# A change to a kernel

A Trainium2 kernel in raw Bass. Each change is traced through the code before it is run; then its result is given, and at the end why.

## The inputs

From the reference program:

~~~python
D_MODEL = 1024
BATCH = 1
SEQ = 512
DEPTH = 1
BRANCH_WIDTH = D_MODEL
N_BRANCH = 3
EPS = 1e-6
NEG_INF = -1e30
FORCED = 1e4
LRU_WIDTH = BRANCH_WIDTH
LRU_BLOCKS = 8
LRU_BLOCK = LRU_WIDTH // LRU_BLOCKS
CONV_WIDTH = 4
LRU_C = 8.0
NSA_HEADS = 16
NSA_KV_HEADS = 4
NSA_GROUP = NSA_HEADS // NSA_KV_HEADS
NSA_HEAD_DIM = BRANCH_WIDTH // NSA_HEADS
NSA_WIDTH = NSA_HEADS * NSA_HEAD_DIM
CMP_BLOCK = 32
CMP_STRIDE = 16
CMP_HIDDEN = 256
SLC_BLOCK = 64
SLC_TOP_N = 8
SLC_Q_BLOCK = 64
WINDOW = 256
Q_BLOCK = 128
GLA_HEADS = 4
GLA_KEY_WIDTH = D_MODEL // 2
GLA_VALUE_WIDTH = BRANCH_WIDTH
GLA_DK = GLA_KEY_WIDTH // GLA_HEADS
GLA_DV = GLA_VALUE_WIDTH // GLA_HEADS
GLA_GATE_RANK = 16
GLA_TAU = 16.0
GLA_CHUNK = 32
REL_BUCKETS = 32
REL_MAX_EXACT = 16
REL_MAX_DIST = 128
D_FF = -(-8 * D_MODEL // (3 * 256)) * 256
IN_WIDTH = sum(IN_SIZES)
DEPTH_2 = 2
N_MIXERS = 2
SSD_D_INNER = 2 * D_MODEL
SSD_HEAD_DIM = 64
SSD_N_HEADS = SSD_D_INNER // SSD_HEAD_DIM
SSD_N_GROUPS = 4
def setup_inputs(seed=0):
    out = dict(first_inputs(seed))
    for name, value in second_inputs(seed + 1).items():
        if name != "x":
            out[name + "_2"] = value
    return out
def setup_inputs(seed=0):
    import zlib
    import numpy as np
    out = dict(_drawn_inputs(seed))
    spreads = {}
    factors = {'lru_b_gates': 8.0,
     'ssd_conv_b_2': 8.0,
     'ssd_d_2': 8.0,
     'ssd_norm_w_2': 8.0,
     'moe_b_router_group_2': 8.0,
     'moe_b_router_expert_2': 7.078}
    for name, (base, spread) in spreads.items():
        noise = np.random.default_rng([zlib.crc32(name.encode()), seed]).standard_normal(out[name].shape)
        drawn = base * np.exp(spread * noise) if base else spread * noise
        out[name] = jnp.asarray(drawn.astype(out[name].dtype))
    for name, factor in factors.items():
        out[name] = (out[name] * factor).astype(out[name].dtype)
    return out
~~~

## The kernel

This version passes the check below. Parts that the changes do not touch are left out, as marked.

~~~python
from contextlib import ExitStack, contextmanager
import numpy as np
import concourse.bass as bass
from concourse import mybir
from concourse.bass import ds
F32 = mybir.dt.float32
F32R = mybir.dt.float32r
I32 = mybir.dt.int32
U32 = mybir.dt.uint32
ALU = mybir.AluOpType
ACT = mybir.ActivationFunctionType
AX = mybir.AxisListType.X
P = 128
S = 512
TT = S // P
D = 1024
KD = D // P
EPS = 1e-6
NEG = -1e30
C_LRU_X, C_LRU_G, C_Q, C_KV = 0, 1024, 2048, 3072
# ... lines 21 to 29 left out
CW = 256
class Settle:
    def __init__(self, eng, sem, base=0):
        self.eng, self.sem, self.base, self.n = eng, sem, base, 0
# ... lines 34 to 39 left out
def stage(nc, *names, also=()):
    sems = [nc.alloc_semaphore(f"{n}_{nc.next_id()}") for n in names]
    with nc.Block() as block:
        yield block, sems
    for sem in RESTING:
        nc.release_semaphore(sem)
    sems = [*sems, *also]
    for sem in sems:
        nc.gpsimd.sem_clear(sem)
    RESTING[:] = sems
class Opening:
    def __init__(self, nc, K, loads, words=2 * KD * P, units=1, ahead=True):
        self.loads, self.loaded = loads, [nc.alloc_semaphore(f"opening_{nc.next_id()}") for _ in loads]
        self.nc, self.K, self.words, self.landed, self.ahead = nc, K, words, 16 * units, ahead
    def begin(self, sp, slots=slice(None)):
        for load, loaded in zip(self.loads[slots], self.loaded[slots]):
# ... lines 56 to 68 left out
    K.opening = loads and Opening(nc, K, **loads)
# ... lines 70 to 76 left out
def opening_gated(K, load, units=2):
# ... lines 78 to 93 left out
    yield dict(opening_rows(K, A.ssd_w_out_2[0]), ahead=False)
    yield opening_columns(K, A.attn_w_qkv_2[0].rearrange("(k p) m -> p k m", p=P), 0, CW)
    yield dict(opening_rows(K, A.attn_w_o_2[0]), ahead=False)
def constants(nc, K):
    K.ident = nc.alloc_sbuf_tensor("ident", [P, P], F32)
    K.vec = nc.alloc_sbuf_tensor("vec", [P, 2, P], F32)
    K.vec_rows = nc.alloc_sbuf_tensor("vec_rows", [P, 2, P], F32)
def vcol(K, name, i=0, n=1):
    half, at = K.col[name]
    return K.vec[:, half, at + i:at + i + n]
def to_channels(nc, K, src, dst, n, scale=None, residues=False, sort=False):
# ... lines 105 to 152 left out
def product(nc, out, a, b, kt, first=0, total=None):
# ... lines 154 to 171 left out
        sb = lambda part, dims: aligned(mem, nc, f"cut_{nc.next_id()}_{part}", dims, F32R)
# ... lines 173 to 188 left out
        self.tiles, self.load, self.multiply, self.evacuate, self.loads, self.bank = tiles, load, multiply, evacuate, loads, bank
# ... lines 190 to 195 left out
def tokens_jobs(nc, w, x, kt, at, evacuate, bank=None):
    half = kt // 2
    wide = lambda slot: slot.rearrange("p (k b) c -> p k (b c)", b=2)
    def multiply(second):
        first = half if second else 0
# ... lines 201 to 208 left out
def tokens_job(nc, x, kt, load, evacuate, rows=lambda t: slice(t * P, (t + 1) * P), bank=None):
# ... lines 210 to 228 left out
def project(nc, K, kt, jobs, passes=1, lead=(), beside=Beside(), begin=True, round_next=True):
# ... lines 230 to 236 left out
    first = 1 if lead else 0
# ... lines 238 to 265 left out
        cut = Cut(mem, K, nc, [P, 2, kt, CW])
# ... lines 267 to 336 left out
        self.nc, self.K, self.o = nc, K, o
# ... lines 338 to 348 left out
def project_model(nc, K, w, kt, x, tail, fresh=None, begin=True, row_scale=None, cut_at=None, slots=None):
# ... lines 350 to 452 left out
        last = nc.tensor.transpose(K.banks[:, (8 * t + k) * P:(8 * t + k + 1) * P], src[:, k * P:(k + 1) * P], K.ident[:, :])
# ... lines 454 to 461 left out
class ResidualTail:
    names = ("g_loaded", "squared", "meaned", "rooted", "inverted", "scaled", "added", "squared2", "meaned2", "rooted2", "inverted2", "normed",
             "turned", "rounded", "split")
    def __init__(self, mem, nc, K, g_row, g_next=None, term=None, junk=None):
        sb = lambda n, s: mem.enter_context(nc.sbuf_tensor(f"rn_{n}_{nc.next_id()}", s, F32))
        self.nc, self.K, self.g_row, self.g_next = nc, K, g_row, g_next
# ... lines 468 to 479 left out
    def scalar(self, act, done):
        g_loaded, squared, meaned, rooted, inverted, scaled, added, squared2, meaned2, rooted2, inverted2, normed, turned, rounded, split = self.sems
        nc, K, stat = self.nc, self.K, self.stat
        for step in range(TT + 3):
# ... lines 484 to 502 left out
            if 2 <= step < TT + 2:
                t = step - 2
                act.wait_ge(turned, t + 1)
                nc.scalar.activation(tile_columns(K.hT.hi, t), turned_tile(K, t), ACT.Copy).then_inc(rounded, 1)
    def vector(self, dve, done):
        g_loaded, squared, meaned, rooted, inverted, scaled, added, squared2, meaned2, rooted2, inverted2, normed, turned, rounded, split = self.sems
        nc, K, stat = self.nc, self.K, self.stat
        for step in range(TT + 3):
            if step < TT:
                t = step
                dve.wait_ge(squared, t + 1)
                nc.vector.tensor_scalar(stat[:, 0, 1, t:t + 1], stat[:, 0, 0, t:t + 1], 1.0 / D, EPS, ALU.mult, ALU.add).then_inc(meaned, 1)
# ... lines 515 to 526 left out
            if self.g_next is not None and 1 <= step <= TT:
                t = step - 1
                dve.wait_ge(squared2, t + 1)
                nc.vector.tensor_scalar(stat[:, 1, 1, t:t + 1], stat[:, 1, 0, t:t + 1], 1.0 / D, EPS, ALU.mult, ALU.add).then_inc(meaned2, 1)
# ... lines 531 to 535 left out
            if step >= 3:
                t = step - 3
                dve.wait_ge(rounded, t + 1)
                nc.vector.tensor_tensor(tile_columns(K.hT.lo, t), turned_tile(K, t), tile_columns(K.hT.hi, t).bitcast(F32), ALU.subtract).then_inc(split, 1)
    on_pool = None
    def tensor(self, pe):
        g_loaded, squared, meaned, rooted, inverted, scaled, added, squared2, meaned2, rooted2, inverted2, normed, turned, rounded, split = self.sems
        for t in range(TT):
# ... lines 544 to 546 left out
            if self.g_next is None:
                pe.wait_ge(added, t + 1)
                turn_tile(self.nc, self.K, self.K.x[:, t, :], t).then_inc(turned, 1)
            else:
                pe.wait_ge(normed, t + 1)
# ... lines 552 to 557 stand in the diff
        words = KD * (EG + NE)
        first = K.ahead_at - 3 * 4 * words
        at = lambda n, part, dtype: nc.alloc_sbuf_tensor_at(f"router{layer}_{part}", [P, KD, EG + NE], dtype, offset=first + 4 * n * words)
# ... lines 561 to 571 stand in the diff
        nc.gpsimd.tensor_copy(cut.hi[:, :, :], self.whole[:, :, :]).then_inc(self.rounded, 1)
        pool.wait_ge(self.rounded, 1)
        nc.gpsimd.tensor_tensor(cut.lo[:, :, :], self.whole[:, :, :], cut.hi[:, :, :].bitcast(F32), ALU.subtract).then_inc(self.is_split, 1)
    def logits(self, x, u):
# ... lines 576 to 580 left out
class LayerNormTail:
    names = ("g_loaded", "mixed", "centred", "squared", "varied", "rooted", "inverted", "shifted", "normed", "turned", "rounded", "split")
    def __init__(self, mem, nc, K, g_row, b_row, dst, sort=False, router=None):
        self.router, self.on_pool = router, router and router.split
        sb = lambda n, s: mem.enter_context(nc.sbuf_tensor(f"ln_{n}_{nc.next_id()}", s, F32))
        self.nc, self.K, self.g_row, self.b_row, self.dst, self.sort = nc, K, g_row, b_row, dst, sort
# ... lines 587 to 596 left out
        K = self.K
# ... lines 598 to 600 left out
    def vector(self, dve, done):
        g_loaded, mixed, centred, squared, varied, rooted, inverted, shifted, normed, turned, rounded, split = self.sems
        nc, K = self.nc, self.K
        for step in range(TT + 3):
            if step < TT:
# ... lines 606 to 608 left out
                nc.vector.tensor_scalar(self.mean[:, t:t + 1], self.total[:, t:t + 1], -1.0 / D, None, ALU.mult).then_inc(centred, 1)
            if 1 <= step <= TT:
                t = step - 1
                dve.wait_ge(squared, t + 1)
                nc.vector.tensor_scalar(self.var[:, t:t + 1], self.square[:, t:t + 1], 1.0 / D, LN_EPS, ALU.mult, ALU.add).then_inc(varied, 1)
# ... lines 614 to 623 left out
            if step >= 3 and isinstance(self.dst, Pair):
                t = step - 3
                dve.wait_ge(rounded, t + 1)
# ... lines 627 to 634 left out
    def scalar(self, act, done):
        g_loaded, mixed, centred, squared, varied, rooted, inverted, shifted, normed, turned, rounded, split = self.sems
        nc, K = self.nc, self.K
        for step in range(TT + 2):
# ... lines 639 to 642 left out
            if step < TT:
# ... lines 644 to 647 left out
                nc.scalar.activation(self.junk[:, :], K.x[:, t, :], ACT.Square, bias=self.mean[:, t:t + 1], accum_out=self.square[:, t:t + 1]).then_inc(squared, 1)
            if 2 <= step < TT + 2 and self.dst is not None:
# ... lines 650 to 655 left out
                last.then_inc(rounded, 1)
    def tensor(self, pe):
# ... lines 658 to 664 left out
        if self.router:
            pe.wait_ge(self.router.is_split, 1)
# ... lines 667 to 678 left out
class RecurrentUnit(Beside):
# ... lines 680 to 684 left out
        sb = lambda n, shape: mem.enter_context(nc.sbuf_tensor(f"lru_{n}", shape, F32))
        self.nc, self.K, self.A, self.xa, self.wg, self.gi, self.y = nc, K, A, xa, wg, gi, y
# ... lines 687 to 706 left out
    def scalar_before(self, act, c):
        nc, K, sp8, u = self.nc, self.K, self.sp8, self.u
        if c == 0:
            act.wait_ge(self.on("zeroed"), 1)
            for n in range(KD):
                nc.scalar.activation(self.xc[:, n, :], self.xa[:, n, 0:S], ACT.Identity, scale=vcol(K, "conv_w", n),
                                     bias=vcol(K, "conv_b", n)).then_inc(self.on("opened"), 1)
# ... lines 714 to 722 left out
    def scalar_after(self, act, c):
        nc, K, sp8, r = self.nc, self.K, self.sp8, self.r
        if c in (1, 2):
            for j in range((c - 1) * KD, c * KD):
                act.wait_ge(self.on("gate_products"), j + 1)
                nc.scalar.activation((r if c == 1 else self.gi)[:, j % KD, :], K.bank[self.BANKS[j % 4]], ACT.Sigmoid,
                                     bias=vcol(K, "lru_b", j)).then_inc(self.on("gated"), 1)
# ... lines 730 to 751 left out
        nc, K, xa, xc = self.nc, self.K, self.xa, self.xc
# ... lines 753 to 801 left out
GW = 640
N_CMP = 31
HD = 64
def entry(nc, K, A):
    rows = K.vec_rows
# ... lines 807 to 811 left out
    K.col = {}
    for half, group in enumerate(parts):
# ... lines 814 to 817 left out
    K.bias_rows = nc.dram_tensor("bias_rows", (16, GW), F32, kind="Internal").ap()
    oh_dram = nc.inline_tensor(rel_bias_constants(), name="bucket_onehot").ap()
    cuts = ((0, S), (S, GW))
    with ExitStack() as mem:
        sb = lambda n, s: mem.enter_context(nc.sbuf_tensor(f"in_{n}", s, F32))
        oh, table, bias = sb("bucket_oh", [33, GW]), sb("rel_table33", [33, 16]), sb("bias_sb", [16, GW])
        h, junk, stat = sb("h", [P, TT, D]), sb("sq", [P, 2, D]), sb("stat", [P, 3, TT])
        with stage(nc, "loaded", "table_loaded", "zeroed", "table_set", "ident_set", "vec_turned", "biased", "copied", "bias_stored",
# ... lines 826 to 844 left out
            def _(pool):
# ... lines 846 to 848 left out
                nc.gpsimd.affine_select(out=K.ident[:, :], in_=K.ident[:, :], compare_op=ALU.not_equal, fill=1.0,
                                        base=0, pattern=[[-1, P]], channel_multiplier=1).then_inc(ident_set, 1)
# ... lines 851 to 916 left out
class CompressionTables(Beside):
    J = 16
    HJ = J // 2
    def __init__(self, nc, K, A, w, spare, offset):
        self.nc, self.K, self.A, self.w = nc, K, A, w
        J, HJ, NC16 = self.J, self.HJ, S // 16
        def at(name, shape, dtype=F32):
# ... lines 924 to 928 left out
        last = at("w1", [P, HJ, 256])
        first = by_unit(K.x[:, :, :].rearrange("p t d -> p (t d)"))
# ... lines 931 to 935 left out
        self.cut = Names()
        self.cut.hi, self.cut.lo = at("cut_hi", [P, KD, LR.stop], F32R), at("cut_lo", [P, KD, LR.stop], F32R)
# ... lines 938 to 943 left out
        A, w = self.A, self.w
# ... lines 945 to 947 left out
        for kind in range(2):
# ... lines 949 to 952 left out
def compressed_and_gates(nc, K, A, src, kcT, vc, gate, bias, T):
    J, HJ, NC16 = T.J, T.HJ, S // 16
    w1, w2, pos, offsets, withpos, hid, cut = T.w1, T.w2, T.pos, T.offsets, T.withpos, T.hid, T.cut
    with stage(nc, "turned", "vec_step", "moved", "added", "products", "acted", "outputs", "stored", "bias_loaded",
# ... lines 957 to 965 left out
        def _(pool):
# ... lines 967 to 969 left out
            nc.gpsimd.affine_select(out=T.far[:, :], in_=T.far[:, :], compare_op=ALU.is_gt, fill=NEG, base=1 - P,
                                    pattern=[[1, P]], channel_multiplier=1).then_inc(far_set, 1)
# ... lines 972 to 1056 left out
        sb = lambda n, s: mem.enter_context(nc.sbuf_tensor(n, s, F32))
# ... lines 1058 to 1081 left out
        bias = sb("nsa_bias", [P, 2, 8, S + P])
# ... lines 1083 to 1111 left out
        sb = lambda n, s: mem.enter_context(nc.sbuf_tensor(f"at_{n}", s, F32))
# ... lines 1113 to 1305 left out
        before, after, whole = self.factors[:, 0], self.factors[:, 1], self.factors[:, 2, :, :, 0]
# ... lines 1307 to 1335 left out
        sb = lambda n, s: mem.enter_context(nc.sbuf_tensor(f"gla_{n}", s, F32))
# ... lines 1337 to 1349 left out
        project(nc, K, KD, jobs, beside=AcrossChunks(nc, qt, ke, decay, factors, q_from_start, k_to_end, q_last, k_first), round_next=False)
# ... lines 1351 to 1512 left out
        sb = lambda n, shape: mem.enter_context(nc.sbuf_tensor(f"glak_{n}", shape, F32))
        self.nc, self.K, self.A, self.qt, self.kt, self.ke, self.decay = nc, K, A, qt, kt, ke, decay
# ... lines 1515 to 1530 left out
        nc, K, b, e, la = self.nc, self.K, self.b, self.e, self.la
# ... lines 1532 to 1554 left out
        nc, K, b, e, la = self.nc, self.K, self.b, self.e, self.la
# ... lines 1556 to 1584 left out
def gated(nc, K, tiles, load, n_loads, x_gate, x_value, func, combine, n_combine, fresh=None):
# ... lines 1586 to 1588 left out
        cut = Cut(mem, K, nc, [P, 2, 2, KD, P])
# ... lines 1590 to 1714 left out
SG, SE, SP, SN = 4, 8, 64, 128
# ... lines 1716 to 1720 left out
        sb = lambda n, s: mem.enter_context(nc.sbuf_tensor(f"dt_{n}", s, F32))
        vec = sb("vec", [SH, 4])
        cut = Pair(mem, nc, "dt_cut", [P, KD, SH])
        e, dt, ecs, keep = (K.raw[0:SH, i * S:(i + 1) * S] for i in range(4))
        wdt = K.raw[:, 4 * S:4 * S + KD * SH].rearrange("p (k h) -> p k h", h=SH)
        bank = lambda k: K.bank[2 + k % RING]
# ... lines 1727 to 1800 left out
class Convolution(Beside):
# ... lines 1802 to 1804 left out
        self.nc, self.K, self.xbc, self.acc = nc, K, xbc, acc
        self.n_tiles = xbc.shape[1]
    def scalar_before(self, act, c):
# ... lines 1808 to 1812 left out
        for q in range(self.GROUP):
            n = c * self.GROUP + q
            self.nc.scalar.activation(self.acc[:, q, :], self.xbc[:, n, 0:S], ACT.Identity, scale=vcol(self.K, "ssd_conv_w", n),
                                      bias=vcol(self.K, "ssd_conv_b", n)).then_inc(opened, 1)
# ... lines 1817 to 1840 left out
        sb = lambda n, s: mem.enter_context(nc.sbuf_tensor(f"ssd_{n}", s, F32))
# ... lines 1842 to 1868 left out
def ssd_scan(nc, K, A, xbc, xtok, z, rows, yT):
    UNITS = [(t, g) for t in range(TT) for g in range(SG)]
    N = len(UNITS)
    GWID = SE * SP
    LAST = TT - 1
    with ExitStack() as mem:
        sb = lambda n, s: mem.enter_context(nc.sbuf_tensor(f"scan_{n}", s, F32))
# ... lines 1876 to 1887 left out
        with stage(nc, "loaded", "masked", "eps_set", "walled", "spread", "exped", "mixed", "scaled", "skipped", "produced", "decayed", "offset", "inner_added",
# ... lines 1889 to 1897 left out
            def _(pool):
# ... lines 1899 to 1901 left out
                nc.gpsimd.affine_select(out=far[:, :], in_=far[:, :], compare_op=ALU.is_ge, fill=-NEG, base=0,
                                        pattern=[[1, P]], channel_multiplier=-1).then_inc(masked, 1)
# ... lines 1904 to 1978 left out
            def channel_tiles(part, u):
                t, g = UNITS[u]
                first = g * (GWID // P)
                return part.homes[first // KD][:, first % KD:first % KD + GWID // P, t * P:(t + 1) * P]
            @block.scalar
            def _(act):
                def exponentials(u):
# ... lines 1986 to 1992 left out
                    for e in range(SE):
                        last = nc.scalar.activation(dec[:, u % 2, e, :], spread_bank[:, e * P:(e + 1) * P], ACT.Exp, scale=-1.0,
                                                    bias=rows[:, 0, t, g * SE + e:g * SE + e + 1])
                    last.then_inc(exped, 1)
                def normalize(u):
# ... lines 1998 to 2003 left out
                    nc.scalar.activation(ss[:, 1, u:u + 1], ss[:, 0, u:u + 1], ACT.Ln, scale=1.0 / GWID, bias=eps[:, :]).then_inc(logged, 1)
# ... lines 2005 to 2008 left out
                def round_high(u):
                    act.wait_ge(turned, u + 1)
                    nc.scalar.activation(channel_tiles(yT.hi, u), turn_banks[u % 2].rearrange("p (k j) -> p k j", j=P), ACT.Copy).then_inc(rounded, 1)
# ... lines 2012 to 2020 left out
            def _(dve):
# ... lines 2022 to 2024 left out
                def gather(u):
# ... lines 2026 to 2035 left out
                    nc.vector.tensor_tensor(heads(y), heads(off_bank[:, :]), per_head(rows[:, 3, t, heads_of(g)]), ALU.mult).then_inc(offset, 1)
# ... lines 2037 to 2040 left out
                    dve.wait_ge(offset, u - SG + 1)
                    dve.wait_ge(inner_added, u - SG + 1)
                    nc.vector.tensor_tensor(y, y, skip[:, :], ALU.add).then_inc(summed, 1)
                def split_low(u):
                    dve.wait_ge(rounded, u + 1)
# ... lines 2046 to 2049 left out
                nc.vector.tensor_copy(one[:, :], K.ident[:, :]).then_inc(walled, 1)
# ... lines 2051 to 2057 left out
EG, EE, NE = 4, 8, 32
HID = 512
KH = HID // P
ER = 64
MORE = S // ER - 1
NOV = 16
NB = NE + NOV
# ... lines 2065 to 2067 left out
ABSENT = 8 * S
# ... lines 2069 to 2073 left out
class ExpertSlots:
    WORDS = 6 * WN
    def __init__(self, nc, K, A, layer):
        self.base = nc.sbuf_base
# ... lines 2078 to 2083 left out
        self.loaded = [[nc.alloc_semaphore(f"w_loaded{layer}_{s}_{which}") for which in range(3)] for s in range(3)]
# ... lines 2085 to 2088 left out
def moe(nc, K, A, layer, tail):
    with ExitStack() as mem:
        sb = lambda n, s, dt=F32: mem.enter_context(nc.sbuf_tensor(f"moe{layer}_{n}", s, dt))
        at = nc.sbuf_base
        assert at == K.slots.base
        sb("slots", [P, K.slots.WORDS])
# ... lines 2095 to 2102 stand in the diff
        K.picked = [nc.alloc_semaphore(f"picked{layer}_{n}") for n in range(2 * TT)]
        picked = nc.alloc_sbuf_tensor_at(f"picked{layer}", [P, 2, TT, D], F32, offset=at)
        K.tail_junk = nc.alloc_sbuf_tensor_at(f"tail_junk{layer}", [P, D], F32, offset=at + 4 * 2 * TT * D)
        K.w_loaded = K.slots.loaded
# ... lines 2107 to 2117 stand in the diff
        iota_r, first_row, steps = sb("iota_r", [P, 2 * ER]), sb("first_row", [P, NE]), sb("steps", [P, MORE])
        g4, e4 = sb("g4", [P, TT, 3, EG]), sb("e4", [P, TT, EG])
        el, cand = sb("el", [P, TT, NE]), sb("cand", [P, TT, NE])
        oh = sb("oh", [P, 3, TT, NE])
# ... lines 2122 to 2127 left out
        beyond, half = sb("beyond", [P, 1]), sb("half", [P, 1])
        absent = sb("absent", [P, NB])
        row, block_of = sb("row", [P, 2, TT], U32), sb("block", [P, 2, TT], U32)
        row_oh, block_oh = sb("row_oh", [P, 2, TT, 2 * ER]), sb("block_oh", [P, 2, TT, NB])
        MX, EX, SM, GI, GW1, M1, I1, M2, I2, DN, T1, T2 = range(12)
        col = lambda i: st[:, i, :]
        wide = lambda i, n: st[:, i, :].unsqueeze(2).broadcast_to([P, TT, n])
        first_rank, first_oh = sb("first_rank", [P, TT, FIRST]), sb("first_oh", [P, TT, FIRST, ER])
# ... lines 2136 to 2156 stand in the diff
                nc.gpsimd.memset(ones[:, :], 1.0).then_inc(made, 1)
                pool.wait_ge(made, 2)
                nc.gpsimd.affine_select(out=before[:, :], in_=before[:, :], compare_op=ALU.is_gt, fill=0.0, base=0,
# ... lines 2160 to 2169 stand in the diff
                    nc.gpsimd.memset(y[:, s, :], 0.0).then_inc(cleared, 1)
                nc.gpsimd.memset(to[:, :], ABSENT).then_inc(cleared, 1)
                pool.wait_ge(cleared, 3)
                for s in range(2):
                    store_rows(nc, K, y, to, s)
            @block.tensor
            def _(pe):
# ... lines 2177 to 2182 left out
                def turn(e):
                    for k in range(KD):
                        for half, rows in halves:
                            last = nc.tensor.matmul(turned_bank[e][rows, k * ER:(k + 1) * ER], token_rows[rows, e, k:HID:KD], K.ident[rows, rows],
                                                    start=True, stop=True)
                    return last
                pe.wait_ge(biased, 1)
# ... lines 2190 to 2196 stand in the diff
                    for b in range(t + 1):
                        nc.tensor.matmul(K.bank[1][:, t * NE:(t + 1) * NE], (before if b == t else ones)[:, :], oh[:, 2, b, :],
                                         start=(b == 0), stop=(b == t))
                for b in range(TT):
                    last = nc.tensor.matmul(K.bank[1][:, TT * NE:(TT + 1) * NE], ones[:, :], oh[:, 2, b, :], start=(b == 0), stop=(b == TT - 1))
                last.then_inc(counted, 1)
                keep_running(nc, K, 6)
                pe.wait_ge(dealt, 1)
                gather(0, range(TT)).then_inc(first_gathered, 1)
                gather(1, range(1))
                pe.wait_ge(rows_kept, 1)
                turn(0).then_inc(first_turned, 1)
                gather(1, range(1, 2))
                pe.wait_ge(first_kept, 1)
# ... lines 2211 to 2216 left out
                last.then_inc(first_gate_up, 1)
                gather(1, range(2, TT)).then_inc(first_gathered, 1)
                pe.wait_ge(placed, 1)
                for n in range(2 * TT):
                    last = nc.tensor.matmul(K.bank[2][:, 0:NB], row_oh[:, n // TT, n % TT, :], block_oh[:, n // TT, n % TT, :],
                                            start=(n == 0), stop=(n == 2 * TT - 1))
# ... lines 2223 to 2236 stand in the diff
                    act.wait_ge(first_turned, e + 1)
                    nc.scalar.activation(xT[:, e, :], turned_bank[e], ACT.Copy).then_inc(first_kept, 1)
            @block.vector
            def _(dve):
                done = Settle(dve, vec_step)
                def first_equal(values, best, iota, n, scratch, index, out):
                    shape = [P, TT, n]
                    done(nc.vector.tensor_tensor(scratch, values, wide(best, n), ALU.is_equal))
                    done(nc.vector.tensor_scalar(scratch, scratch, -FAR_INDEX, FAR_INDEX, ALU.mult, ALU.add))
                    done(nc.vector.tensor_tensor(scratch, scratch, iota[:, 0:n].unsqueeze(1).broadcast_to(shape), ALU.add))
# ... lines 2247 to 2253 stand in the diff
                gl = lg[:, :, 0:EG]
                done(nc.vector.tensor_reduce(col(MX), gl, AX, ALU.max))
                nc.vector.tensor_tensor(g4[:, :, 0, :], gl, wide(MX, EG), ALU.subtract).then_inc(asked, 1)
                first_equal(gl, MX, iota_e, EG, g4[:, :, 2, :], GI, e4[:, :, :])
# ... lines 2258 to 2280 left out
                nc.vector.tensor_tensor(first_oh[:, :, :, :], iota_r[:, :].rearrange("p (e r) -> p e r", e=FIRST).unsqueeze(1).broadcast_to([P, TT, FIRST, ER]),
                                        first_rank[:, :, :].unsqueeze(3).broadcast_to([P, TT, FIRST, ER]), ALU.is_equal).then_inc(dealt, 1)
# ... lines 2283 to 2309 left out
                last.then_inc(placed, 1)
# ... lines 2311 to 2318 left out
                for less in range(2, 5):
                    done(nc.vector.tensor_scalar(pairs[:, less - 1:less], npairs[:, :], 2.0, float(NE - less), ALU.mult, ALU.add))
                done(nc.vector.tensor_scalar(pairs[:, 4:5], npairs[:, :], float(NE // 2 - 1), None, ALU.add))
                done(nc.vector.memset(idx[:, NB:NB + 2], ABSENT))
# ... lines 2323 to 2329 stand in the diff
        nc.tensor.matmul(K.bank[bank][:, 0:P], K.ident[:, :], K.ident[:, :], start=True, stop=True)
def store_rows(nc, K, y, to, s):
    nc.gpsimd.indirect_dma_start(out=K.y_rows, out_offset=bass.IndirectOffsetOnAxis(ap=to[:, s:s + 1], axis=0),
                                 in_=y[:, s, :], in_offset=None, bounds_check=4 * S - 1, oob_is_err=False).then_inc(K.y_stored[s], 16)
def moe_experts(nc, K, A, layer, expert, pairs, idx, place, raw, x, y, to, xT, weight, picked, tail):
# ... lines 2335 to 2341 stand in the diff
        tail = tail(mem)
        with stage(nc, "named", "asked", "x_turned", "x_kept", "gate_up_ready", "gate_done", "h_ready", "h_turned", "h_kept", "down_ready", "y_kept",
                   "directed", "x_scaled", "summed", "out_stored", *tail.names) as (
                block, (named, asked, x_turned, x_kept, gate_up_ready, gate_done, h_ready, h_turned, h_kept, down_ready, y_kept, directed,
                        x_scaled, summed, out_stored, *tail.sems)):
            normed = tail.sems[8]
            def mix(dve, t, done):
                if t == 0:
                    dve.wait_ge(x_scaled, 1)
                dve.wait_ge(K.picked[2 * t], 16)
                nc.vector.scalar_tensor_tensor(out=K.x[:, t, :], in0=picked[:, 0, t, :], scalar=weight[:, 0, t:t + 1], in1=K.x[:, t, :],
                                               op0=ALU.mult, op1=ALU.add).then_inc(summed, 1)
                dve.wait_ge(K.picked[2 * t + 1], 16)
# ... lines 2355 to 2358 left out
            w_loaded, x_loaded, y_stored = K.w_loaded, K.x_gathered, K.y_stored
# ... lines 2360 to 2368 left out
            def _(sp):
# ... lines 2370 to 2372 left out
                def first(b):
# ... lines 2374 to 2398 left out
                            w_loaded[1 + part][which], 16)
                load(named(but_two), 0, DOWN, down_ready, but_three)
                load(named(n * 2 - 1), 1, DOWN, down_ready, but_two)
                tail.loads(sp)
# ... lines 2403 to 2413 stand in the diff
                    for t in range(TT):
                        sp.wait_ge(normed, t + 1)
                        sp.dma_start(K.out[t * P:(t + 1) * P, :], K.x[:, t, :]).then_inc(out_stored, 16)
                    sp.wait_ge(out_stored, 16 * TT)
            @block.gpsimd
            def _(pool):
                def gather(s, b):
                    nc.gpsimd.tensor_copy(col[:, s:s + 1], idx[:, ds(b, 1)]).then_inc(named, 1)
                    pool.wait_ge(named, b - FIRST + 1)
# ... lines 2423 to 2446 stand in the diff
                pool.sem_inc(asked, 1)
                if K.opening:
                    K.opening.round_pool(pool)
            @block.tensor
            def _(pe):
                def turn_x(s, i):
# ... lines 2453 to 2459 stand in the diff
                    pe.wait_ge(w_loaded[slot][GATE], loaded)
                    pe.wait_ge(w_loaded[slot][UP], loaded)
                    for k in range(KD):
                        for which, rows in ((GATE, left), (UP, right)):
# ... lines 2464 to 2482 left out
                def down(s, b, slot, loaded):
                    pe.wait_ge(h_kept, b + 1)
                    pe.wait_ge(w_loaded[slot][DOWN], loaded)
                    pe.wait_ge(y_kept, b + 1)
# ... lines 2487 to 2491 left out
                pe.sem_inc(y_kept, 2)
# ... lines 2493 to 2528 left out
            def _(act):
                def keep_x(s, b):
                    act.wait_ge(x_turned, b + 1)
                    nc.scalar.activation(xT[:, s, :], TX[:, :], ACT.Copy).then_inc(x_kept, 1)
                def make_gate(s, b):
                    act.wait_ge(gate_up_ready, b + 1)
                    nc.scalar.activation(gate[:, s, :], GU[s][left, :], ACT.Silu).then_inc(gate_done, 1)
                def keep_h(s, b):
                    act.wait_ge(h_turned, b + 1)
                    nc.scalar.activation(hT[:, s, :], HB[:, 0:KH * ER], ACT.Copy).then_inc(h_kept, 1)
                def store(s, i, b):
                    act.wait_ge(down_ready, b + 1)
                    act.wait_ge(y_stored[s], i * 16 + 16)
                    nc.scalar.activation(y[:, s, :], DB[s][:, :], ACT.Copy).then_inc(y_kept, 1)
# ... lines 2543 to 2561 left out
            def _(dve):
                nc.vector.tensor_scalar(K.x[:, :, :], K.x[:, :, :], ALPHA, None, ALU.mult).then_inc(x_scaled, 1)
                with dve.Fori(0, pairs_used(dve)) as i:
                    for s in range(2):
                        b = i * 2 + s
                        dve.wait_ge(gate_done, b + 1)
                        nc.vector.tensor_tensor(h[:, s, :], gate[:, s, :], GU[s][right, :], ALU.mult).then_inc(h_ready, 1)
# ... lines 2569 to 2573 left out
    half = ROPE // 2
    inv = (500000.0 ** (-np.arange(0, ROPE, 2, dtype=np.float32) / ROPE)).astype(np.float32)
    sign, freq = np.ones((P, 1), np.float32), np.zeros((P, 1), np.float32)
    for base in (0, HD):
# ... lines 2578 to 2586 left out
class Rotation(Beside):
# ... lines 2588 to 2591 left out
        self.nc, self.K, self.A, self.turn, self.posi, self.scratch = nc, K, A, turn, posi, scratch
# ... lines 2593 to 2614 left out
    def angles(self, dve, k):
        const_loaded, posed, vec_step, reduced, taken, cleared = self.sems[:6]
# ... lines 2617 to 2631 left out
        done = self.done
# ... lines 2633 to 2703 left out
        sb = lambda n, s: mem.enter_context(nc.sbuf_tensor(f"ar_{n}", s, F32))
# ... lines 2705 to 2823 left out
    def norm(layer, n, dst, sort=False):
        return lambda mem: LayerNormTail(mem, nc, K, A.ln_g_2[layer, n], A.ln_b_2[layer, n], dst, sort, None if n else K.router)
    for layer, mixer in enumerate((ssd, attention)):
        K.router, K.tail_junk, K.slots = Router(nc, K, A, layer), None, ExpertSlots(nc, K, A, layer)
        mixer(nc, K, A, norm(layer, 0, K.hT))
        moe(nc, K, A, layer, norm(layer, 1, None if layer else K.hT, sort=True))
def program(nc, A, out):
# ... lines 2831 to 2838 left out
    K.y_rows = nc.dram_tensor("y_rows", (2 * 2 * S, HID), F32, kind="Internal").ap()
# ... lines 2840 to 2893 left out
~~~

## The check

Each version is built for the chip and then run in the instruction-level simulator with its race detector on. The run must end, and the outputs must be finite and agree with the reference within bounds. A version can fail by a data race, a semaphore race, a deadlock, NaN or inf, wrong values, a read of memory that it has not written, or a refusal by the build. The simulator fills memory that was never written with NaN and refuses most reads of bytes that still belong to an earlier tile.

## Change 1, to the kernel above

~~~diff
--- before.py
+++ after.py
@@ -552,6 +552,7 @@
                 turn_tile(self.nc, self.K, self.term[:, t, :], t).then_inc(turned, 1)
         pe.wait_ge(split, 1)
         keep_running(self.nc, self.K, BEHIND_TILES, 0)
+ROUTER_BIAS = 64
 class Router:
     def __init__(self, nc, K, A, layer):
         self.nc, self.K, self.A, self.layer = nc, K, A, layer
@@ -561,11 +562,16 @@
         self.whole = at(0, "whole", F32)
         self.cut = Names()
         self.cut.hi, self.cut.lo = at(1, "hi", F32R), at(2, "lo", F32R)
-        self.loaded, self.rounded, self.is_split = (nc.alloc_semaphore(f"router{layer}_{n}") for n in ("loaded", "rounded", "is_split"))
+        self.bias = nc.alloc_sbuf_tensor_at(f"router{layer}_bias", [EG + NE, 1], F32, offset=first - ROUTER_BIAS)
+        self.loaded, self.rounded, self.is_split, self.bias_loaded = (
+            nc.alloc_semaphore(f"router{layer}_{n}") for n in ("loaded", "rounded", "is_split", "bias_loaded"))
     def loads(self, sp):
         A, layer = self.A, self.layer
         sp.dma_start(self.whole[:, :, 0:EG], A.moe_w_router_group_2[layer].rearrange("(k p) m -> p k m", p=P)).then_inc(self.loaded, 16)
         sp.dma_start(self.whole[:, :, EG:], A.moe_w_router_expert_2[layer].rearrange("(k p) m -> p k m", p=P)).then_inc(self.loaded, 16)
+        column = lambda x: bass.AP(x.tensor, x.offset, [[1, int(np.prod(x.shape))], [1, 1]])
+        sp.dma_start(self.bias[0:EG, :], column(A.moe_b_router_group_2[layer])).then_inc(self.bias_loaded, 16)
+        sp.dma_start(self.bias[EG:, :], column(A.moe_b_router_expert_2[layer])).then_inc(self.bias_loaded, 16)
     def split(self, pool):
         nc, cut = self.nc, self.cut
         pool.wait_ge(self.loaded, 32)
@@ -2095,8 +2101,8 @@
         weight = sb("weight", [P, 2, TT])
         expert = sb("expert", [1, NB], I32)
         pairs = sb("pairs", [1, 5], I32)
-        idx, place = sb("idx", [ER, NB + 2], U32), sb("place", [P, NB], U32)
-        x, y, to = sb("x", [ER, 2, D]), sb("y", [P, 2, HID]), sb("to", [P, 2], U32)
+        idx, place = sb("idx", [P, NB + 2], U32), sb("place", [P, NB], U32)
+        x, y, to = sb("x", [P, 2, HID]), sb("y", [P, 2, HID]), sb("to", [P, 2], U32)
         xT = sb("xT", [P, 2, KD * ER])
         K.y_stored = [nc.alloc_semaphore(f"y_stored{layer}_{s}") for s in range(2)]
         K.x_gathered = [nc.alloc_semaphore(f"x_gathered{layer}_{s}") for s in range(2)]
@@ -2107,11 +2113,10 @@
         moe_route(nc, K, A, layer, weight, expert, pairs, idx, place, K.slots.raw, x, y, to, xT)
         moe_experts(nc, K, A, layer, expert, pairs, idx, place, K.slots.raw, x, y, to, xT, weight, picked, tail)
 def moe_route(nc, K, A, layer, weight, expert, pairs, idx, place, raw, x, y, to, xT):
-    K.x_rows = nc.dram_tensor(f"x_rows{layer}", (S, D), F32, kind="Internal").ap()
+    K.x_rows = nc.dram_tensor(f"x_rows{layer}", (2 * S, HID), F32, kind="Internal").ap()
     with ExitStack() as mem:
         sb = lambda n, s, dt=F32: mem.enter_context(nc.sbuf_tensor(f"rt{layer}_{n}", s, dt))
         NL = EG + NE
-        br = sb("b", [NL, 1])
         lgT, lg = sb("logitT", [NL, S]), sb("logit", [P, TT, NL])
         before, ones = sb("before", [P, P]), sb("ones", [P, P])
         iota_e, iota_b, iota_t = sb("iota_e", [P, NE]), sb("iota_b", [P, NB]), sb("iota_t", [P, 2, TT])
@@ -2136,21 +2141,20 @@
         token_rows = nc.alloc_sbuf_tensor_at(f"token_rows{layer}", [P, FIRST, HID], F32, offset=K.ahead_at)
         gathered_bank, turned_bank = (K.bank[3], K.bank[6]), K.bank[4:6]
         halves = ((0, slice(0, ER)), (1, slice(ER, 2 * ER)))
-        with stage(nc, "dealt", "first_gathered", "rows_kept", "first_turned", "first_kept", "first_gate_up", "loaded", "made", "biased", "logits", "vec_step",
+        with stage(nc, "dealt", "first_gathered", "rows_kept", "first_turned", "first_kept", "first_gate_up", "made", "biased", "logits", "vec_step",
                    "asked", "exped", "counted", "x_stored", "placed", "listed", "cleared") as (
-                block, (dealt, first_gathered, rows_kept, first_turned, first_kept, first_gate_up, loaded, made, biased, logits, vec_step,
+                block, (dealt, first_gathered, rows_kept, first_turned, first_kept, first_gate_up, made, biased, logits, vec_step,
                         asked, exped, counted, x_stored, placed, listed, cleared)):
             @block.sync
             def _(sp):
-                column = lambda x: bass.AP(x.tensor, x.offset, [[1, int(np.prod(x.shape))], [1, 1]])
-                sp.dma_start(br[0:EG, :], column(A.moe_b_router_group_2[layer])).then_inc(loaded, 16)
-                sp.dma_start(br[EG:NL, :], column(A.moe_b_router_expert_2[layer])).then_inc(loaded, 16)
-                sp.dma_start(K.x_rows.rearrange("(t p) d -> p t d", p=P), K.x[:, :, :]).then_inc(x_stored, 16)
+                for half in range(2):
+                    sp.dma_start(K.x_rows[half * S:(half + 1) * S, :].rearrange("(t p) c -> p t c", p=P),
+                                 K.x[:, :, half * HID:(half + 1) * HID]).then_inc(x_stored, 16)
                 K.slots.load(sp, 1, 1, (DOWN,))
                 K.slots.load(sp, 2, 2, (GATE, UP, DOWN))
                 sp.wait_ge(first_gate_up, 1)
                 K.slots.load(sp, 0, 3, (GATE, UP))
-                sp.wait_ge(x_stored, 16)
+                sp.wait_ge(x_stored, 32)
             @block.gpsimd
             def _(pool):
                 nc.gpsimd.memset(before[:, :], 1.0).then_inc(made, 1)
@@ -2160,11 +2164,12 @@
                                         pattern=[[1, P]], channel_multiplier=-1).then_inc(made, 1)
                 nc.gpsimd.iota(iota_e[:, :], pattern=[[1, NE]], base=0, channel_multiplier=0, allow_small_or_imprecise_dtypes=True).then_inc(made, 1)
                 nc.gpsimd.iota(iota_b[:, :], pattern=[[1, NB]], base=0, channel_multiplier=0, allow_small_or_imprecise_dtypes=True).then_inc(made, 1)
-                nc.gpsimd.iota(iota_t[:, :], pattern=[[S, 2], [P, TT]], base=1, channel_multiplier=1, allow_small_or_imprecise_dtypes=True).then_inc(made, 1)
+                nc.gpsimd.iota(iota_t[:, :], pattern=[[2 * S, 2], [P, TT]], base=1, channel_multiplier=1, allow_small_or_imprecise_dtypes=True).then_inc(made, 1)
                 nc.gpsimd.iota(beyond[:, :], pattern=[[0, 1]], base=ABSENT, channel_multiplier=1, allow_small_or_imprecise_dtypes=True).then_inc(made, 1)
                 nc.gpsimd.iota(iota_r[:, :], pattern=[[0, 2], [1, ER]], base=0, channel_multiplier=0, allow_small_or_imprecise_dtypes=True).then_inc(made, 1)
                 nc.gpsimd.iota(first_row[:, :], pattern=[[ER, NE]], base=0, channel_multiplier=0, allow_small_or_imprecise_dtypes=True).then_inc(made, 1)
                 nc.gpsimd.iota(steps[:, :], pattern=[[ER, MORE]], base=ER, channel_multiplier=0, allow_small_or_imprecise_dtypes=True).then_inc(made, 1)
+                pool.wait_ge(placed, 1)
                 for s in range(2):
                     nc.gpsimd.memset(x[:, s, :], 0.0)
                     nc.gpsimd.memset(y[:, s, :], 0.0).then_inc(cleared, 1)
@@ -2190,7 +2195,7 @@
                 for t in range(TT):
                     last = nc.tensor.transpose(K.bank[3][:, t * NL:(t + 1) * NL], lgT[:, t * P:(t + 1) * P], K.ident[0:NL, 0:NL])
                 last.then_inc(logits, 1)
-                keep_running(nc, K, 26)
+                keep_running(nc, K, 34)
                 pe.wait_ge(made, 10)
                 pe.wait_ge(asked, 2)
                 for t in range(TT):
@@ -2223,14 +2228,16 @@
                 last.then_inc(listed, 1)
                 pe.wait_ge(rows_kept, 2)
                 turn(1).then_inc(first_turned, 1)
+                keep_running(nc, K, 8)
             @block.scalar
             def _(act):
-                act.wait_ge(loaded, 32)
-                nc.scalar.activation(lgT[:, :], K.bank[0][0:NL, :], ACT.Identity, bias=br[:, :]).then_inc(biased, 1)
+                act.wait_ge(K.router.bias_loaded, 32)
+                nc.scalar.activation(lgT[:, :], K.bank[0][0:NL, :], ACT.Identity, bias=K.router.bias[:, :]).then_inc(biased, 1)
                 act.wait_ge(asked, 1)
                 nc.scalar.activation(g4[:, :, 1, :], g4[:, :, 0, :], ACT.Exp).then_inc(exped, 1)
                 act.wait_ge(asked, 2)
                 nc.scalar.activation(col(EX), col(T1), ACT.Exp).then_inc(exped, 1)
+                nc.scalar.activation(g4[:, :, 1, :], g4[:, :, 0, :], ACT.Silu)
                 for e in range(FIRST):
                     act.wait_ge(first_gathered, e + 1)
                     nc.scalar.activation(token_rows[:, e], gathered_bank[e], ACT.Copy).then_inc(rows_kept, 1)
@@ -2247,7 +2254,7 @@
                     done(nc.vector.tensor_reduce(col(index), scratch, AX, ALU.min))
                     done(nc.vector.tensor_tensor(out, wide(index, n), iota[:, 0:n].unsqueeze(1).broadcast_to(shape), ALU.is_equal))
                 nc.vector.memset(half[0:ER, :], -1.0)
-                done(nc.vector.memset(half[ER:, :], 2.0 * S - 1.0))
+                done(nc.vector.memset(half[ER:, :], S - 1.0))
                 dve.wait_ge(logits, 1)
                 dve.wait_ge(made, 10)
                 done(nc.vector.tensor_copy(lg[:, :, :], K.bank[3][:, 0:TT * NL].rearrange("p (t n) -> p t n", t=TT)))
@@ -2323,7 +2330,7 @@
                 dve.wait_ge(listed, 1)
                 done(nc.vector.tensor_scalar(absent[:, :], K.bank[2][:, 0:NB], 0.5, beyond[:, :], ALU.is_lt, ALU.mult))
                 done(nc.vector.scalar_tensor_tensor(out=place[:, :], in0=K.bank[2][:, 0:NB], scalar=half[:, :], in1=absent[:, :], op0=ALU.add, op1=ALU.add))
-                done(nc.vector.tensor_scalar(idx[:, 0:NB], place[0:ER, :], ABSENT + S - 1, None, ALU.bitwise_and))
+                done(nc.vector.tensor_scalar(idx[:, 0:NB], place[:, :], ABSENT + 2 * S - 1, None, ALU.bitwise_and))
 BETWEEN_TILES, BEHIND_TILES = 8, 12
 def keep_running(nc, K, n, bank=7):
     for _ in range(n):
@@ -2335,7 +2342,7 @@
     weights_d = expert_weights(A, layer)
     with ExitStack() as mem:
         sb = lambda n, s, dt=F32: mem.enter_context(nc.sbuf_tensor(f"ex{layer}_{n}", s, dt))
-        col = sb("col", [ER, 2], U32)
+        col = sb("col", [P, 2], U32)
         gate, h, hT = sb("gate", [ER, 2, HID]), sb("h", [ER, 2, HID]), sb("hT", [P, 2, KH * ER])
         GU, DB, TX, HB = K.bank[0:2], K.bank[2:4], K.bank[4], K.bank[5]
         left, right = slice(0, ER), slice(ER, 2 * ER)
@@ -2403,11 +2410,11 @@
                 for s in range(2):
                     sp.wait_ge(y_stored[s], n * 16 + 16)
                 sp.sem_inc(asked, 1)
-                rows = K.y_rows.rearrange("(h q) c -> q h c", h=2)
+                rows = K.y_rows.rearrange("(k h q) c -> k q h c", k=2, h=2)
                 for t in range(TT):
                     for k in range(2):
                         sp.dma_start(picked[:, k, t, :].rearrange("p (h c) -> p h c", h=2),
-                                     rows[k * S + t * P:k * S + (t + 1) * P]).then_inc(K.picked[2 * t + k], 16)
+                                     rows[k, t * P:(t + 1) * P]).then_inc(K.picked[2 * t + k], 16)
                 if K.opening:
                     K.opening.begin(sp)
                 if tail.dst is None:
@@ -2423,24 +2430,25 @@
                     pool.sem_inc(asked, 1)
                     nc.gpsimd.indirect_dma_start(out=x[:, s, :], out_offset=None, in_=K.x_rows,
                                                  in_offset=bass.IndirectOffsetOnAxis(ap=col[:, s:s + 1], axis=0),
-                                                 bounds_check=S - 1, oob_is_err=False).then_inc(x_loaded[s], 16)
-                def scatter(s, b):
-                    pool.wait_ge(y_kept, b + 3)
+                                                 bounds_check=2 * S - 1, oob_is_err=False).then_inc(x_loaded[s], 16)
+                def scatter(s, i, b):
+                    pool.wait_ge(y_stored[s], i * 16 + 16)
                     nc.gpsimd.tensor_copy(to[:, s:s + 1], place[:, ds(b, 1)]).then_inc(directed, 1)
                     pool.wait_ge(directed, b + 1)
+                    pool.wait_ge(y_kept, b + 3)
                     pool.sem_inc(asked, 1)
                     store_rows(nc, K, y, to, s)
                 for s in range(2):
                     gather(s, FIRST + s)
                 for s in range(2):
-                    scatter(s, s)
+                    scatter(s, 0, s)
                 n = pairs_used(pool)
                 with pool.Fori(1, n) as i:
                     for s in range(2):
                         pool.wait_ge(x_turned, i * 2 + s + 1)
                         pool.sem_inc(asked, 1)
                         gather(s, i * 2 + s + 2)
-                        scatter(s, i * 2 + s)
+                        scatter(s, i, i * 2 + s)
                 pool.wait_ge(x_loaded[1], n * 16)
                 for s in range(2):
                     pool.wait_ge(y_stored[s], n * 16 + 16)
@@ -2453,7 +2461,8 @@
                     pe.wait_ge(x_loaded[s], i * 16)
                     pe.sem_inc(asked, 1)
                     for k in range(KD):
-                        last = nc.tensor.transpose(TX[:, k * ER:(k + 1) * ER], x[:, s, k:D:KD], K.ident[0:ER, 0:ER])
+                        for rows in (left, right):
+                            last = nc.tensor.matmul(TX[rows, k * ER:(k + 1) * ER], x[rows, s, k:HID:KD], K.ident[rows, rows], start=True, stop=True)
                     last.then_inc(x_turned, 1)
                 def gate_up(s, i, slot, loaded):
                     pe.wait_ge(x_kept, i * 2 + s + 1)
~~~

### Trace

1. Hunks in order.
- `ROUTER_BIAS = 64`: `Router` gets a `[36, 1]` fp32 tensor at `first - 64`, a semaphore `bias_loaded`, and two DMAs in `loads`.
- `moe`: `idx` becomes `[P, NB+2]`; `x` goes from `[64, 2, 1024]` to `[128, 2, 512]`.
- `moe_route`: `x_rows` becomes `(1024, 512)`; `br` and `loaded` go; two stores replace one, and the wait is 32.
- Pool: `iota_t` step is 2S, and `pool.wait_ge(placed, 1)` precedes the memsets.
- PE: `keep_running` goes 26 to 34, with 8 more at the end on bank 7.
- ACT: `lgT` bias comes from the router; an extra Silu goes from `g4[..0..]` to `g4[..1..]`.
- DVE: `half[ER:]` is S-1, and the mask is `ABSENT + 2 * S - 1`.
- Experts: `col` is `[P, 2]`, `y_rows` is read as `(k h q)`, the gather bound is 2S-1, scatter waits are reordered, and `turn_x` uses two 64-row matmuls.

2. Bias lifetime. `words = 8 * 36 = 288`, so `first = ahead_at - 3456`. The bias takes 4 bytes per partition from `ahead_at - 3520`, below `whole`, and 64 bytes hold it. Partitions 0..3 and 4..35 are written by two DMAs of 16 each. ACT reads only after `act.wait_ge(K.router.bias_loaded, 32)`, so landing is covered. Does another tensor own those bytes between the load and the read? The mixer tails and route buffers are allocated from a base that is not printed, and `K.ahead_at` is not printed either. The total cannot be formed. The route side shrinks by 4096 bytes through `x`. This remains the least visible placement, with no overlap shown.

3. Removed waits. `loaded` had two increments and one wait, `act.wait_ge(loaded, 32)`; all are removed, and both name lists drop it at the same position. The router semaphore is named per layer and is outside `stage`, so no clear touches it here.

4. Row stores. Half 0 puts token q's columns 0..511 in row q; half 1 puts columns 512..1023 in row 512+q. Each adds 16, and `sp.wait_ge(x_stored, 32)` is the full count. The name `half` in the sync function is local to it, so the DVE function still sees the SBUF tensor `half`.

5. Index arithmetic. `iota_t` gives 1 + 1024k + token. The listing matmul puts that value in partitions r and 64+r because `iota_r` repeats over `[0, 2]`. Adding -1 gives `place = 1024k + token` on the left; adding 511 gives `1024k + 512 + token` on the right. The mask is 4096 + 1023 = 5119. For k=1, token=5, left 1029 masks to 5 and right 1541 masks to 517, matching step 4. Last case: k=1, token=511, right gives 2047, masked 1023, the bound itself.

6. Absent slots. `beyond` is 4096+p. Left p=1 gives 4096, masked 4096, above 1023 and skipped. Left p=0 gives 4095: the mask leaves 1023, which is in bounds. Does that spoil anything? It reads a written, finite half row into an unused slot, and its scatter index stays 4095 > 2047, so the result is dropped. Right p=64 gives 4096+64+511 = 4671, masked 4671, skipped; p=127 gives 4734, also skipped. Unused slots stay finite because both memsets of `x[:, s, :]` cover all 128 partitions.

7. Output side. Scatter writes row 1024k + 512h + token. The read view `(k h q)` with k=2, h=2 has q=512: the same formula. `rows[k, t*P:(t+1)*P]` is `[128, 2, 512]`, equal to the destination shape. All of rows 0..2047 belong to some (k, h, token).

8. Pool wait on `placed`. Can it close a cycle? `made` increments number ones, before, the affine select, and seven iotas: 10, all before the new wait. DVE and PE need `made` 10. The printed `cleared` users are Pool only, and PE's `pe.wait_ge(placed, 1)` hangs on DVE likewise. No printed wait leads from `placed` back to the memsets. After them `cleared` reaches 3 (y0, y1, to), and both stores give `y_stored` 16.

9. Scatter reordering. For i=0, `y_stored[s] >= 16` is met by the route store. `to` is then written, `directed >= b+1` orders the copy, and `y_kept >= b+3` orders ACT's `y` before the DMA. For i=1, the wait is 32: the route store plus i=0's store, every DMA issued on that semaphore, so a partial mixture cannot fill it. For general i it is 16(i+1), and the next store is issued later by the same queue. ACT's wait on `y_stored` is the same value and does not depend on the Pool copy. At the end, `n*16+16` agrees. Moving the `to` copy ahead of `y_kept` is therefore ordered by the line `pool.wait_ge(y_stored[s], i * 16 + 16)`.

10. `turn_x`. `x[rows, s, k:512:8]` has 64 columns on 64 partitions; the identity block is 64×64. Left output partition m holds feature 8m+k, right partition 64+m holds 512+8m+k = 8(64+m)+k. That equals the old transpose's partition p = 8p+k. `TX` columns run to 512, one bank. The two tiles differ in rows, and the PSUM page warns about two row tiles in one bank × quadrant; here left writes quadrants 0-1 and right 2-3. Each `start=True` clears only the quadrants it writes, and nothing accumulates. Matmuls finish in program order, as the Trainium skill's "TensorE: Matmul & The Clock Gate" states, so the increment on the last one covers all sixteen.

11. Gather reuse. `x[:, s]` is refilled after `x_turned >= i*2+s+1`, and that increment is now on the sixteenth matmul. `col` and `idx` share 128 partitions, so the copy shapes agree. `memset(idx[:, NB:NB+2], ABSENT)` covers the widened partitions.

12. The Silu. It writes `g4[:, :, 1, :]`, the bytes the first Exp made, with no increment. Does DVE still need the exponentials? ACT has passed `act.wait_ge(asked, 2)`, which orders it after whatever DVE did before the second `asked`. The DVE lines that read slot 1 fall in 2258 to 2280, left out. If the sum is taken before the second `asked`, the write is safe; if after it, it races. The printed lines do not settle this. The source slot 0 is written before `asked` 1, so the input is defined; Silu is already used in `make_gate`.

13. PE fillers. The 8 added matmuls follow `turn(1)` and write bank 7, which no printed route consumer reads (banks 0-6 serve the stage). They end before the block does.

14. Weighing. Every printed index, count and tile shape closes. Two open places rest on unseen lines: the Silu overwriting slot 1, which would be met as a data race, and the bias's address. The riskiest new access whose line is visible is the early write of `to`, closed by the `y_stored` wait of step 9. The forecast is a pass, with the Silu race as the main alternative.

Verdict before the run: it passes the check (chance of passing: 66 in 100).

### Result

The version passed the check. It also gave the right result on a Trainium2 chip.

## Why change 1 passed

A near version deadlocked:

~~~text
DeadlockException: Deadlock detected!
simulate(): machine quiescent with 27 timeline(s) still parked — deadlock:
  core 0 I-12108: parked on SemWait { wait: SyncWait { sync_type: semaphore, id: 100, ant_name: Some("first_gate_up_12086"), wait_mode: sem_ge_imm, wait_value: Some(1), wait_reg: None }, receive_overhead_ns: 0 }
  core 0 I-12124: parked on SemWait { wait: SyncWait { sync_type: semaphore, id: 104, ant_name: Some("placed_12095"), wait_mode: sem_ge_imm, wait_value: Some(1), wait_reg: None }, receive_overhead_ns: 35 }
[cut]
~~~

From that version to this one:

~~~diff
--- before.py
+++ after.py
@@ -2169,6 +2169,6 @@
                 nc.gpsimd.iota(iota_r[:, :], pattern=[[0, 2], [1, ER]], base=0, channel_multiplier=0, allow_small_or_imprecise_dtypes=True).then_inc(made, 1)
                 nc.gpsimd.iota(first_row[:, :], pattern=[[ER, NE]], base=0, channel_multiplier=0, allow_small_or_imprecise_dtypes=True).then_inc(made, 1)
+                nc.gpsimd.iota(steps[:, :], pattern=[[ER, MORE]], base=ER, channel_multiplier=0, allow_small_or_imprecise_dtypes=True).then_inc(made, 1)
                 pool.wait_ge(placed, 1)
-                nc.gpsimd.iota(steps[:, :], pattern=[[ER, MORE]], base=ER, channel_multiplier=0, allow_small_or_imprecise_dtypes=True).then_inc(made, 1)
                 for s in range(2):
                     nc.gpsimd.memset(x[:, s, :], 0.0)
~~~

The riskiest place is `pool.wait_ge(placed, 1)`, because the DVE stream that raises `placed` first stands at `dve.wait_ge(made, 10)`, and PE also holds `pe.wait_ge(made, 10)`. Pool makes exactly ten increments of `made`: two memsets, one `affine_select` and seven iotas. The tenth is the iota of `steps`. In this version it stands before the Pool wait, so `made` reaches 10 without needing `placed`.

The near version had that iota after the wait. `made` then stopped at 9. DVE could not pass its wait, so `last.then_inc(placed, 1)` never ran and Pool never issued the tenth increment. The message shows I-12124 parked on `placed` for value 1; this is likely the Pool wait, since PE has one too and no engine is named. I-12108, parked on `first_gate_up`, fits SP's `sp.wait_ge(first_gate_up, 1)`, which is downstream. The `made` waiters are not in the printed part of the message.

The deciding rule comes from the code: on one in-order queue, every increment that the producer of `placed` needs must precede the wait on `placed`. The memsets and stores after the wait raise only `cleared` and `y_stored`, which no printed line on the path to `placed` waits for. The run on the chip gave the right result.

The trace in hindsight. The forecast was right. Step 8 decided it: it counted `made` to 10 before the new wait and looked for a way back from `placed`. Step 2 (the bias address) and step 12 (the Silu over slot 1 of `g4`) rested on left-out lines and were left open. The pass settles that no race or overlap was reported there in the simulator, and the chip's right result agrees; the lines that order them remain unseen. The Silu race named as the main alternative did not show in this version.

To carry over. When a wait is inserted into an engine's in-order stream, count the increments before it against every wait that the producer of the awaited semaphore must pass; one increment left behind the new wait closes a cycle.
